# A change to a kernel

A Trainium2 kernel in raw Bass. Each change is traced through the code before it is run; then its result is given, and at the end why.

## The inputs

From the reference program:

~~~python
D_MODEL = 1024
BATCH = 1
SEQ = 128
DEPTH = 2
DEC_BATCH = 1
DEC_SEQ = 256
PAST_LEN = 128
GRID_W = 64
N_Q_HEADS = 8
N_KV_HEADS = 2
GQA_GROUP = N_Q_HEADS // N_KV_HEADS
HEAD_DIM = 64
AXIS_DIM = HEAD_DIM // 2
ATTN_WIDTH = N_Q_HEADS * HEAD_DIM
KV_WIDTH = N_KV_HEADS * HEAD_DIM
ROPE_THETA = 10000.0
Q_BLOCK = 128
HGRN_HEADS = 4
HGRN_K = 128
HGRN_V = 128
HGRN_WIDTH = HGRN_HEADS * HGRN_K
HGRN_CHUNK = 64
N_EXPERTS = 16
N_GROUPS = 4
EXPERTS_PER_GROUP = N_EXPERTS // N_GROUPS
TOP_K = 2
D_FF = 512
EPS = 1e-6
IN_WIDTHS = (ATTN_WIDTH, KV_WIDTH, KV_WIDTH, HGRN_WIDTH, HGRN_WIDTH, HGRN_WIDTH, HGRN_WIDTH, HGRN_WIDTH, D_MODEL, D_MODEL)
IN_COLS = ATTN_WIDTH + 2 * KV_WIDTH + 5 * HGRN_WIDTH + 2 * D_MODEL
kernel_name = 'hybrid_gqa_hgrn2_moe_diffusion_step'
F32 = jnp.float32
_drawn_inputs = setup_inputs
def setup_inputs(seed: int = 0) -> dict:
    key = jax.random.key(seed)
    ks = jax.random.split(key, 32)
    def nrm(k, shape, scale=1.0):
        return jax.random.normal(k, shape, F32) * scale
    return {
        'x_prompt': nrm(ks[0], (BATCH, SEQ, D_MODEL)),
        'x_sample': nrm(ks[1], (DEC_BATCH, DEC_SEQ, D_MODEL)),
        'cache_k': nrm(ks[2], (DEC_BATCH, DEPTH, N_KV_HEADS, PAST_LEN, HEAD_DIM)),
        'cache_v': nrm(ks[3], (DEC_BATCH, DEPTH, N_KV_HEADS, PAST_LEN, HEAD_DIM)),
        'state_fwd': nrm(ks[4], (DEC_BATCH, DEPTH, HGRN_HEADS, HGRN_K, HGRN_V), 0.5),
        'state_bwd': nrm(ks[5], (DEC_BATCH, DEPTH, HGRN_HEADS, HGRN_K, HGRN_V), 0.5),
        'c': nrm(ks[6], (DEC_BATCH, D_MODEL)),
        'c_ctx': nrm(ks[7], (D_MODEL,)),
        'norm1_w': 1.0 + nrm(ks[8], (DEPTH, D_MODEL), 0.02),
        'norm2_w': 1.0 + nrm(ks[9], (DEPTH, D_MODEL), 0.02),
        'w_mod': nrm(ks[10], (DEPTH, D_MODEL, 6 * D_MODEL), 0.5 * D_MODEL ** -0.5),
        'b_mod': nrm(ks[11], (DEPTH, 6 * D_MODEL), 0.02),
        'w_in': nrm(ks[12], (DEPTH, D_MODEL, IN_COLS), D_MODEL ** -0.5),
        'q_norm_w': 1.0 + nrm(ks[13], (DEPTH, HEAD_DIM), 0.02),
        'k_norm_w': 1.0 + nrm(ks[14], (DEPTH, HEAD_DIM), 0.02),
        'hgrn_lb_fwd': 1.0 + nrm(ks[15], (DEPTH, HGRN_WIDTH), 0.1),
        'hgrn_lb_bwd': 1.0 + nrm(ks[16], (DEPTH, HGRN_WIDTH), 0.1),
        'hgrn_norm_w': 1.0 + nrm(ks[17], (DEPTH, HGRN_V), 0.02),
        'w_br_attn': nrm(ks[18], (DEPTH, ATTN_WIDTH, D_MODEL), ATTN_WIDTH ** -0.5),
        'w_br_hgrn': nrm(ks[19], (DEPTH, HGRN_WIDTH, D_MODEL), HGRN_WIDTH ** -0.5),
        'w_out': nrm(ks[20], (DEPTH, D_MODEL, D_MODEL), D_MODEL ** -0.5),
        'w_router': nrm(ks[21], (D_MODEL, N_EXPERTS), D_MODEL ** -0.5),
        'b_router': nrm(ks[22], (N_EXPERTS,), 0.01),
        'w_exp_gate': nrm(ks[23], (DEPTH, N_EXPERTS, D_MODEL, D_FF), D_MODEL ** -0.5),
        'w_exp_up': nrm(ks[24], (DEPTH, N_EXPERTS, D_MODEL, D_FF), D_MODEL ** -0.5),
        'w_exp_down': nrm(ks[25], (DEPTH, N_EXPERTS, D_FF, D_MODEL), D_FF ** -0.5),
    }
def setup_inputs(seed=0):
    import zlib
    import numpy as np
    out = dict(_drawn_inputs(seed))
    spreads = {}
    factors = {'cache_k': 3.142,
     'state_fwd': 8.0,
     'state_bwd': 8.0,
     'norm1_w': 2.798,
     'q_norm_w': 8.0,
     'k_norm_w': 2.86,
     'hgrn_norm_w': 4.239}
    for name, (base, spread) in spreads.items():
        noise = np.random.default_rng([zlib.crc32(name.encode()), seed]).standard_normal(out[name].shape)
        drawn = base * np.exp(spread * noise) if base else spread * noise
        out[name] = __import__('jax').numpy.asarray(drawn.astype(out[name].dtype))
    for name, factor in factors.items():
        out[name] = (out[name] * factor).astype(out[name].dtype)
    return out
~~~

## The kernel

This version passes the check below. Parts that the changes do not touch are left out, as marked.

~~~python
from contextlib import ExitStack
import numpy as np
import concourse.bass as bass
from concourse import mybir
F32 = mybir.dt.float32
I32 = mybir.dt.int32
U8 = mybir.dt.uint8
ALU = mybir.AluOpType
ACT = mybir.ActivationFunctionType
AX = mybir.AxisListType
P = 128
D = 1024
KC = D // P
NT = 3
TOK = NT * P
DEPTH = 2
NQ, NKV, HD = 8, 2, 64
HH, HK = 4, 128
SEG = HH * NT
NE, NG, EPG = 16, 4, 4
FF = 512
BLK = 64
EPS = 1e-6
GRID_W = 64
ROPE_THETA = 10000.0
MAX_EXTRA = 12
# ... lines 27 to 33 stand in the diff
MOD_LEV = 8
COL_MODS = [0, 1, 2, 3, 12, 13, 14, 15]
ROW_MODS = [m for m in range(DEPTH * MODS) if m not in COL_MODS]
def mix_units(L):
    lev = [("mod", MOD_LEV * (L + 1) + j) for j in range(KC)]
    units = [("mod", m) for m in range(MOD_FIRST)] if L == 0 else []
    for kind in ("q", "kv", "hq", "ff", "fb", "i", "g"):
        units.append((kind, 0))
        if L == 0 and kind in MOD_BEHIND:
            units += [("mod", MOD_BEHIND[kind] + i) for i in range(2)]
# ... lines 44 to 74 left out
            + [("wo", n) for n in range(2 * NT)])
GROUPS = [groups(L) for L in range(DEPTH)]
ALL_GROUPS = [(L, g) for L in range(DEPTH) for g in GROUPS[L]]
GROUP_NO = {lg: n for n, lg in enumerate(ALL_GROUPS)}
def unit_slots(L):
    slots, held = [], [0] * MIX_SLOTS
    for n, u in enumerate(MIX_UNITS[L]):
        s = (n if L == 0 else (n + 3) % MIX_SLOTS) if n < MIX_SLOTS else held.index(min(held))
        held[s] = GROUP_NO[L, last_group(u)]
        slots.append(s)
# ... lines 85 to 91 stand in the diff
ATT_STEPS = 4 * NT
ATT_AT = {g: k for k, g in enumerate([("hq", 3)] + [("ff", h) for h in range(HH)] + [("fb", h) for h in range(HH)]
                                     + [("i", t) for t in range(NT)] + [("g", 0), ("g", 1)])}
NLEV = 7
LEV_STEPS = NLEV + 1
LEV_TILES = LEV_STEPS * NT
O_BANK = (6, 7, 2)
SMALL_LOADS = 16 * 9
# ... lines 100 to 105 stand in the diff
    c = np.zeros((P, NCONST), np.float32)
    c[:, C_ID:C_ID + P] = np.eye(P)
    c[:, C_TRI:C_TRI + P] = np.triu(np.ones((P, P)), 1)
    c[:, C_ONE:C_ONE + P] = 1.0
    c[:, C_IOTA:C_IOTA + BLK] = np.arange(BLK)
    c[:, C_E64:C_E64 + NE] = BLK * np.arange(NE)
    c[:, C_OB:C_OB + NE] = (NE - 1) * BLK - BLK * np.arange(NE)
    c[:, C_BEFORE:C_BEFORE + 16] = np.tril(np.ones((4, 4)), -1).reshape(-1)
    for cnd in range(2):
        c[16 * cnd::32, C_SEL + 16 * cnd:C_SEL + 16 * (cnd + 1)] = 1.0
# ... lines 116 to 124 left out
    masks = np.zeros((P, LEV_STEPS, P), np.uint8)
# ... lines 126 to 131 left out
def build(nc, a, o):
    y_prompt, y_sample, new_k, new_v, new_sf, new_sb = o
    mod_scr = nc.dram_tensor("mod_scr", [DEPTH, 2, 6 * D], F32, kind="Internal").ap()
    y_scr = nc.dram_tensor("y_scr", [YROWS, D], F32, kind="Internal").ap()
    x_scr = nc.dram_tensor("x_scr", [XROWS, D], F32, kind="Internal").ap()
    with ExitStack() as ctx:
        def sb(name, shape, dt=F32):
            return ctx.enter_context(nc.sbuf_tensor(name, shape, dt))
        def sem(name):
            return ctx.enter_context(nc.semaphore(name))
# ... lines 142 to 144 left out
        hT_gen = sb("hT_gen", [P, KC * TOK + 9240])
# ... lines 146 to 171 left out
        nov = sb("nov", [1, NE], I32)
# ... lines 173 to 175 left out
        iota = const[:, C_IOTA:C_IOTA + BLK]
        S = ring[:, 4:6, :].rearrange("p a b -> p (a b)")
# ... lines 178 to 201 left out
        St_out = kg[0][:, 0:1024].rearrange("p (d h v) -> p d h v", d=2, h=HH)
        St2 = kg[1][:, 0:1024].rearrange("p (d h v) -> p d h v", d=2, h=HH)
        mergedT = hrow[:, :, :].rearrange("p t c -> p (t c)").rearrange("p (j t) -> p j t", j=KC)
        mergedS = S[:, 0:KC * TOK].rearrange("p (j t) -> p j t", j=KC)
        gs = E[0][:, 0:768].rearrange("p (b t) -> p b t", b=2)
        wo_tmp = W[0][:, 0:1024].rearrange("p (b c) -> p b c", b=2)
        weights = [ring[:, s, :] for s in range(6)] + [MB, hT_gen[:, 0:4096], rows_nw[:, :]]
        off = [4096 - KC * TOK]
        def g(n):
            off[0] += n
# ... lines 212 to 226 stand in the diff
        rlog = y_o[:, 0:TOK]
        sc, sel, rank, top, oh0, oh1, selm, pos, t48, idxa = [g(NT * NE) for _ in range(10)]
        cmp1, cmp2 = gsil[:, 0:192], actb[:, 0:192]
        gsum, grank, gb = g(12), g(12), g(12)
        cnt, novf, ovs, ob = g(16), g(16), g(16), g(16)
        idxf, wsum, wrec = g(6), g(NT), g(NT)
        results = gen[:, 0:2 * NT * D].rearrange("p (t c d) -> p t c d", t=NT, c=2)
        zeros = S[:, 7936:8192]
        pG = [ctx.enter_context(nc.psum_tensor(f"pG{i}", [P, 512], F32)) for i in range(2)]
        pS = ctx.enter_context(nc.psum_tensor("pS", [P, 2, 512], F32))
        pX = [ctx.enter_context(nc.psum_tensor(f"pX{i}", [P, 512], F32)) for i in range(4)]
        bank = [pG[0][:, :], pG[1][:, :], pS[:, 0, :], pS[:, 1, :]] + [x[:, :] for x in pX]
# ... lines 239 to 317 left out
        rt_log = sem("rt_log")
        rt_logv = sem("rt_logv")
        rt_T = sem("rt_T")
        rt_sc = sem("rt_sc")
        rt_sel = sem("rt_sel")
        rt_pos = sem("rt_pos")
        route_ready = sem("route_ready")
        e_P = sem("e_P")
        e_gather = sem("e_gather")
# ... lines 327 to 333 stand in the diff
        e_xT = sem("e_xT")
        e_gate = sem("e_gate")
        e_up = sem("e_up")
        e_silu = sem("e_silu")
        e_act = sem("e_act")
        e_aTp = sem("e_aTp")
# ... lines 340 to 346 stand in the diff
        v_dma = sem("v_dma")
        y_all = sem("y_all")
        yg_in = [sem(f"yg_in{t}") for t in range(NT)]
        x_done = sem("x_done")
        dve_own = sem("dve_own")
        pool_own = sem("pool_own")
        out_done = sem("out_done")
        block = ctx.enter_context(nc.Block())
        def loads_before(L, s):
            return sum(SLOT_LOADS[l][s] + EXPERT_LOADS[s] for l in range(L))
# ... lines 357 to 385 left out
        def bc(ap, shape, axis):
            return ap.unsqueeze(axis).broadcast_to(shape)
        @block.sync
        def _(sp):
# ... lines 390 to 398 left out
            def unit(L, name):
                s = UNIT_SLOT[L][UNIT_NO[L][name]]
                kind, i = name
                dst = ring[:, s, :].rearrange("p (k n) -> p k n", k=KC)
                if kind == "mod":
                    c0 = 512 * (i % MODS)
                    src = a["w_mod"][i // MODS].rearrange("(k p) n -> p k n", p=P)[:, :, c0:c0 + 512]
                elif kind == "wba" or kind == "wbh":
                    dst = ring[:, s, :].rearrange("p (k n) -> p k n", k=4)
# ... lines 408 to 410 left out
                else:
                    width = 256 if kind == "kv" else 512
                    c0 = COL0[name]
                    dst = dst[:, :, 0:width]
                    src = a["w_in"][L].rearrange("(k p) n -> p k n", p=P)[:, :, c0:c0 + width]
                sp.dma_start(dst, src).then_inc(landed[s], 16)
            def expert(L, e, s0, part):
                if part < 2:
                    src = a[("w_exp_gate", "w_exp_up")[part]][L, e, :, :].rearrange("(p k) n -> p (k n)", p=P)
                    dst = weights[s0 + part]
                else:
                    src = a["w_exp_down"][L, e, :, :].rearrange("(a p c) n -> p a (c n)", a=2, p=P)
                    dst = weights[s0 + part].rearrange("p (a m) -> p a m", a=2)
                return sp.dma_start(dst, src).then_inc(landed[s0 + part], 16)
            def count_further(e):
                sp.reg_add(ov, ov, sp.value_load(nov[0:1, bass.ds(e, 1)], min_val=0, max_val=5))
            def further_done(e, gate_and_up=False):
                count_further(e)
                sp.wait_ge(v_pe, sp.snap(ov) * 4 + (V0 - 2 if gate_and_up else V0))
            for L in range(DEPTH):
                for n, name in enumerate(MIX_UNITS[L]):
                    if n >= MIX_SLOTS:
# ... lines 433 to 451 stand in the diff
                                         bc(zeros, [P, 4, 256], 1)).then_inc(x_zero, 16)
                        sp.dma_start(x_scr[XROWS - BLK:XROWS, :].rearrange("p (a c) -> p a c", a=4),
                                     bc(zeros[0:BLK, :], [BLK, 4, 256], 1)).then_inc(x_zero, 16)
                for slot in FIRST_EXPERTS[L]:
                    if slot < MIX_SLOTS:
                        last = max(n for n in range(NU[L]) if UNIT_SLOT[L][n] == slot)
                        sp.wait_ge(group, gno(L, last_group(MIX_UNITS[L][last])) + 1)
# ... lines 459 to 465 stand in the diff
                sp.wait_ge(h_ready, NT * (2 * L + 2))
                expert(L, 2, 6, 0)
                sp.wait_ge(rt_log, L + 1)
                expert(L, 2, 6, 1)
                sp.wait_ge(route_ready, L + 1)
                sp.wait_ge(e_gather, 2 * (L + 1))
                sp.wait_ge(x_put, 16 * 2 * NT * (L + 1))
# ... lines 473 to 500 stand in the diff
                sp.wait_ge(x_done, NT * (DEPTH - 1) + t + 1)
                sp.dma_start(y_sample[0, (t - 1) * P:t * P, :], xs[:, t, :]).then_inc(out_done, 16)
            sp.wait_ge(out_done, 16 * NT)
            sp.wait_ge(st_stored, 16 * 2 * DEPTH)
            sp.wait_ge(kv_stored, 16 * 2 * DEPTH)
        @block.gpsimd
        def _(pool):
            own = [0]
            def link(ins):
# ... lines 510 to 514 left out
            def load_mod(L, v, dst, s):
                for cnd in range(2):
                    src = mod_scr[L, cnd:cnd + 1, v * D:(v + 1) * D]
                    pool.dma_start(modb[:, dst, cnd, :], src.broadcast_to([P, D])).then_inc(s, 16)
            def mean_root(s, n, stat0, width, done):
                pool.wait_ge(s, n)
                return pool.tensor_tensor(stat[:, stat0:stat0 + width], stat[:, stat0:stat0 + width],
                                          half[:, 0:width], ALU.pow).then_inc(done, 1)
# ... lines 523 to 525 left out
            for L in range(DEPTH):
                for t in range(NT):
                    mean_root(ms_done, 2 * NT * L + t + 1, t, 1, rstd_done)
                if L == 0:
                    pool.wait_ge(landed[3], 16)
                    for n, (dst, name, w) in enumerate(((qnw, "q_norm_w", HD), (knw, "k_norm_w", HD), (hnw, "hgrn_norm_w", HK))):
                        for l in range(DEPTH):
                            pool.dma_start(dst[:, l, :], a[name][l:l + 1, :].broadcast_to([P, w])).then_inc(small_in, 16)
# ... lines 534 to 545 left out
                for n in range(2 * NT):
# ... lines 547 to 554 left out
                    link(pool.tensor_tensor(x, x, bc(stat[:, r0:r0 + heads], [P, heads, HD], 2), ALU.mult))
                    last = pool.tensor_tensor(x, x, bc(w, [P, heads, HD], 1), ALU.mult)
                    if t > 0:
# ... lines 558 to 564 left out
                        pool.tensor_tensor(A, x, bc(cos, [P, heads, HD], 1), ALU.mult)
                        for b in range(2):
                            last = pool.tensor_tensor(B5[:, :, :, b, :], x5[:, :, :, 1 - b, :],
                                                      bc(sin[:, :, b, :], [P, heads, 2, 16], 1), ALU.mult)
# ... lines 569 to 590 left out
                for d, dst in ((0, E[0]), (1, W[0])):
                    pool.wait_ge(lv_mm, LEV_TILES * L + NT * (LEV_STEPS - 1 + d))
                    end = Cs[d][:, :, 128:129].broadcast_to([P, SEG, P])
                    pool.tensor_tensor(dst.rearrange("p (s t) -> p s t", s=SEG), end, Cs[d][:, :, 1 - d:129 - d],
                                       ALU.subtract).then_inc(fin_D, 1)
                for t in range(NT):
                    pool.wait_ge(sg_mul, NT * L + t + 1)
                    s4 = sg[:, t, :].rearrange("p (h v) -> p h v", h=HH)
                    pool.tensor_tensor(s4, s4, bc(hnw[:, L, :], [P, HH, HK], 1), ALU.mult).then_inc(sg_ready, 1)
# ... lines 600 to 606 left out
                pool.wait_ge(st_ready, 4 * (L + 1))
                load_mod(L, 3, 0, mods_in)
                load_mod(L, 4, 1, mods_in)
                for t in range(NT):
                    mean_root(ms_done, NT * (2 * L + 1) + t + 1, t, 1, rstd_done)
                pool.wait_ge(x_mid, 2 * NT * (L + 1))
                load_mod(L, 5, 2, gate_in)
                pool.wait_ge(x_zero, X0)
                pool.wait_ge(route_ready, L + 1)
                for t in range(NT):
                    for c in range(2):
                        pool.indirect_dma_start(x_scr[:, :], bass.IndirectOffsetOnAxis(ap=idx[:, c, t:t + 1], axis=0),
                                                hrow[:, t, :], None).then_inc(x_put, 16)
                pool.wait_ge(y_all, L + 1)
                for t in range(NT):
                    for c in range(2):
                        pool.indirect_dma_start(results[:, t, c, :], None, y_scr[:, :],
                                                bass.IndirectOffsetOnAxis(ap=idx[:, c, t:t + 1], axis=0)
                                                ).then_inc(yg_in[t], 16)
        @block.scalar
        def _(act):
            def sync_group(L, name):
                act.wait_ge(group, gno(L, name) + 1)
                return bank[gno(L, name) % 2]
# ... lines 631 to 636 stand in the diff
            act.activation(lbe[:, 1:3, :], lbe[:, 1:3, :], ACT.Exp).then_inc(lb_ready, 1)
            act.wait_ge(landed[0], 16)
            act.dma_start(xs[:, 0, :], a["x_prompt"][0]).then_inc(x_in, 16)
            act.dma_start(xs[:, 1:3, :], a["x_sample"][0].rearrange("(t p) c -> p t c", p=P)).then_inc(x_in, 16)
            further = act.alloc_register("act_further")
            further_l = act.alloc_register("act_further_layer")
            act.reg_mov(further, 0)
            def mod_copy(L, m):
                ps = sync_group(L, ("mod", m))
                if m - 2 in COL_MODS:
# ... lines 647 to 650 left out
            def mod_store(L, m):
# ... lines 652 to 655 left out
                for cnd in range(2):
                    dst = mod_scr[m // MODS, cnd:cnd + 1, 512 * (m % MODS):512 * (m % MODS + 1)]
                    act.dma_start(dst, mod_parts(m)[r + 16 * cnd:r + 16 * cnd + 1, :]).then_inc(mod_stored[m % 2], 16)
# ... lines 659 to 669 left out
            def scale_y(L, t):
                act.wait_ge(yg_in[t], 32 * (L + 1))
# ... lines 672 to 697 left out
            def att(L, k):
                if k < ATT_STEPS:
                    nk = P if k % NT == 0 else 3 * P
                    c0 = 80 + 8 * (k % 2)
# ... lines 702 to 704 left out
                    for u in range(2):
                        act.activation(prob[:, k % 2, u, 0:nk], bank[2 + u][:, 0:nk], ACT.Exp,
                                       bias=stat[:, c0 + 2 + u:c0 + 3 + u], scale=float(HD) ** -0.5,
                                       accum_out=stat[:, c0 + 4 + u:c0 + 5 + u]).then_inc(at_exp, 1)
# ... lines 709 to 720 left out
            for L in range(DEPTH):
# ... lines 722 to 798 left out
                for d in range(2):
                    dst = (new_sf, new_sb)[d][0, L].rearrange("h k v -> k h v")
                    act.dma_start(dst, St_out[:, d, :, :]).then_inc(st_stored, 16)
# ... lines 802 to 811 left out
                        act.wait_ge(merged, KC * L + j - 1)
                    act.activation(gs[:, j % 2, :], ps[:, 0:TOK], ACT.Sigmoid).then_inc(gh_ready, 1)
                norm2(L)
                act.wait_ge(rt_T, L + 1)
                act.activation(sc, bank[3][:, 0:NT * NE], ACT.Sigmoid).then_inc(rt_sc, 1)
                for hf in range(2):
                    act.wait_ge(e_gather, 2 * L + hf + 1)
                    act.copy(xT01[:, :, 4 * hf:4 * hf + 4, :],
                             bank[4 * hf].rearrange("p (k e s) -> p e k s", k=4, e=2)).then_inc(e_xT01, 1)
# ... lines 821 to 850 stand in the diff
                                              x_scr[bass.ds(row + BLK, BLK), 512 * hf:512 * (hf + 1)]).then_inc(xo_got, 16)
                            act.wait_ge(v_dve, b * 4 + 5)
                            for hf in range(2):
                                act.dma_start(y_scr[bass.ds(row, BLK), 512 * hf:512 * (hf + 1)],
# ... lines 855 to 869 stand in the diff
                for t in range(2 if L + 1 < DEPTH else NT):
                    scale_y(L, t)
        @block.vector
        def _(dve):
            own = [0]
            def link(ins):
                own[0] += 1
                ins.then_inc(dve_own, 1)
                dve.wait_ge(dve_own, own[0])
# ... lines 879 to 883 left out
            dve.sem_inc(e_act, 1)
            dve.sem_inc(v_dve, 1)
            dve.memset(half[:, :], -0.5)
            dve.memset(brow[:, :, :], 0.0)
            dve.memset(zeros, 0.0).then_inc(zeroed, 1)
            dve.wait_ge(prow_T, 1)
            for cnd in range(2):
                ins = dve.tensor_copy(cst[:, :, cnd, :], bc(bank[2][:, 8 * cnd:8 * cnd + 8], [P, KC, 16], 2))
# ... lines 892 to 921 left out
            def mod_cols(m):
                l, v, k0 = m // MODS, m % MODS // 2, 4 * (m % 2)
                ps = sync_group(0, ("mc", m))[:, 0:8].rearrange("p (k c) -> p k c", c=2)
                dst = modT[:, l, v, k0:k0 + 4, :]
                if v == 0:
                    ins = dve.tensor_copy(dst, ps)
                else:
                    ins = dve.scalar_tensor_tensor(dst, ps, 1.0, bc(nwT[:, l, k0:k0 + 4], [P, 4, 2], 2),
# ... lines 930 to 947 left out
            def combine(L, t, part):
                y0, y1 = results[:, t, 0, :], results[:, t, 1, :]
                if part == 0:
                    dve.wait_ge(yg_in[t], 32 * (L + 1))
# ... lines 952 to 966 left out
            def att(L, k):
                if k < ATT_STEPS:
                    nk = P if k % NT == 0 else 3 * P
                    c0 = 80 + 8 * (k % 2)
                    dve.wait_ge(at_scores, ATT_STEPS * L + k + 1)
                    link(dve.tensor_reduce(stat[:, c0:c0 + 2], pS[:, :, 0:nk], AX.X, ALU.max))
                    dve.tensor_scalar(stat[:, c0 + 2:c0 + 4], stat[:, c0:c0 + 2], -float(HD) ** -0.5, None,
                                      ALU.mult).then_inc(at_max, 1)
                    dve.wait_ge(at_exp, 2 * (ATT_STEPS * L + k + 1))
                    link(dve.reciprocal(stat[:, c0 + 6:c0 + 8], stat[:, c0 + 4:c0 + 6]))
                    for u in range(2):
                        x = prob[:, k % 2, u, 0:nk]
                        ins = dve.tensor_scalar(x, x, stat[:, c0 + 6 + u:c0 + 7 + u], None, ALU.mult)
# ... lines 980 to 1005 left out
            def lev_mask(L, s):
                if s >= 0:
                    for t in range(NT):
# ... lines 1009 to 1013 left out
                        dve.copy_predicated(A4, bc(masks[:, s, :], [P, HH, P], 1),
# ... lines 1015 to 1019 left out
            def fin(L, i, dst, src):
                dve.wait_ge(fin_E, 4 * L + i + 1)
                dve.tensor_tensor(dst, dst, src, ALU.mult).then_inc(fin_W, 1)
# ... lines 1023 to 1026 left out
            further = dve.alloc_register("dve_further")
            dve.reg_mov(further, 0)
            for L in range(DEPTH):
# ... lines 1030 to 1145 left out
                for t in range(NT):
# ... lines 1147 to 1149 left out
                    link(dve.tensor_tensor(o4, bank[O_BANK[t]].rearrange("p (h v) -> p h v", h=HH),
                                           bc(stat[:, 64 + 4 * t:68 + 4 * t], [P, HH, HK], 2), ALU.mult))
# ... lines 1152 to 1175 left out
                def xT_view(dst):
                    return dst.rearrange("p (a c) s -> p c a s", a=2)
                def xT_src(b):
                    return bank[b].rearrange("p (c a s) -> p c a s", c=4, a=2)
                def pairs(x):
                    return x.rearrange("p (q c) -> p q c", c=2)
                def by_pairs(x):
                    return x.rearrange("p (c q) -> p q c", c=2)
                def aT_dst(dst):
                    return dst.rearrange("p (a c) s -> p c a s", a=2)
# ... lines 1186 to 1193 left out
                def ranks(out, x, n):
# ... lines 1195 to 1203 left out
                    link(dve.tensor_tensor(b3, b3, bc(before, [P, n, 16], 1), ALU.mult))
                    link(dve.tensor_tensor(cmp1[:, 0:16 * n], cmp1[:, 0:16 * n], cmp2[:, 0:16 * n], ALU.add))
                    link(dve.tensor_reduce(out.rearrange("p (n j) -> p n j", j=4), a4, AX.X, ALU.add))
                link(dve.tensor_tensor(t3(sel), t3(sc), bc(br[:, :], [P, NT, NE], 1), ALU.add))
# ... lines 1208 to 1212 left out
                gbb = bc(gb, [P, NT * NG, 4], 2)
# ... lines 1214 to 1232 left out
                link(dve.tensor_tensor(Pm[:, :, :, :], iota.unsqueeze(1).unsqueeze(1).broadcast_to([P, NT, 2, BLK]),
                                       posm[:, :, 0:2].unsqueeze(3).broadcast_to([P, NT, 2, BLK]),
                                       ALU.is_equal))
                dve.sem_inc(e_P, 1)
                link(dve.tensor_scalar(novf, cnt, float(BLK), None, ALU.is_gt))
                for b in range(2, TOK // BLK):
                    link(dve.scalar_tensor_tensor(novf, cnt, float(BLK * b), novf, ALU.is_gt, ALU.add))
                dve.tensor_copy(nov[:, :], novf[0:1, :])
                link(dve.tensor_tensor_scan(ovs, ones[:, 0:NE], novf, 0.0, ALU.mult, ALU.add))
                link(dve.tensor_tensor(ovs, ovs, novf, ALU.subtract))
                link(dve.scalar_tensor_tensor(ob, ovs, float(BLK), const[:, C_OB:C_OB + NE], ALU.mult, ALU.add))
                link(dve.scalar_tensor_tensor(t3(idxa), t3(pos), float(BLK), bc(ob, [P, NT, NE], 1),
                                              ALU.is_ge, ALU.mult))
                link(dve.tensor_tensor(idxa, idxa, pos, ALU.add))
                link(dve.tensor_tensor(t3(idxa), t3(idxa), bc(const[:, C_E64:C_E64 + NE], [P, NT, NE], 1), ALU.add))
                for c, oh in enumerate((oh0, oh1)):
                    link(dve.tensor_tensor(t48, idxa, oh, ALU.mult))
                    link(dve.tensor_reduce(idxf[:, NT * c:NT * (c + 1)], t3(t48), AX.X, ALU.add))
# ... lines 1251 to 1257 stand in the diff
                                      ALU.mult).then_inc(e_act, 1)
# ... lines 1259 to 1275 stand in the diff
                            dve.wait_ge(v_pe, b * 4 + 7)
# ... lines 1277 to 1288 stand in the diff
                combine(DEPTH - 1, t, 1)
        @block.tensor
        def _(pe):
            def transpose(out, in_, n=P):
                return pe.transpose(out, in_, ident[0:n, 0:n])
            def unit_in(L, name):
                s, n = landed_n(L, name)
                pe.wait_ge(landed[s], n)
                if name[0] in ("wba", "wbh"):
# ... lines 1298 to 1350 left out
            def cols(L, name, w, c0, src, nk):
                ps = start_group(L, name)
                for k in range(nk):
                    ins = pe.matmul(ps[:, 0:TOK], w[:, k, c0:c0 + P], src[:, k, :], start=(k == 0), stop=(k == nk - 1))
                finish_group(ins)
            def norm_turn(n, t):
                pe.wait_ge(h_ready, NT * n + t + 1)
                for hf in range(2):
                    for c in range(4):
                        k = 4 * hf + c
                        ins = transpose(bank[2 + 2 * t + hf][:, P * c:P * (c + 1)], hrow[:, t, P * k:P * (k + 1)])
                    ins.then_inc(hT_made, 1)
            def idle_products(n, b):
                for _ in range(n):
# ... lines 1365 to 1426 left out
            def block64(dst_gate, dst_up, x, wg, wu):
                last = []
                for dst, w in ((dst_gate, wg), (dst_up, wu)):
                    if w is None:
                        continue
                    for k in range(KC):
                        for hf in range(2):
                            ins = pe.matmul(dst[64 * hf:64 * hf + 64, 0:256], x[:, k, :], w[:, k, 256 * hf:256 * (hf + 1)],
                                            start=(k == 0), stop=(k == KC - 1))
                    last.append(ins)
                return last[-1]
            def gather01(dst, hf):
                for k in range(4):
                    for t in range(NT):
                        ins = pe.matmul(dst[:, P * k:P * (k + 1)], hrow[:, t, P * (4 * hf + k):P * (4 * hf + k + 1)],
                                        Pm[:, t, :, :].rearrange("p e s -> p (e s)"), start=(t == 0), stop=(t == NT - 1))
                return ins
            def down64(dst, x, w):
                for k in range(4):
                    for hf in range(2):
                        ins = pe.matmul(dst[64 * hf:64 * hf + 64, :], x[:, k, :], w[:, k, 512 * hf:512 * (hf + 1)],
                                        start=(k == 0), stop=(k == 3))
                return ins
            def turn(dst, src, n, c0=0):
                for c in range(c0, n):
                    ins = transpose(dst[:, P * c:P * (c + 1)], src[:, P * c:P * (c + 1)])
                return ins
            further = pe.alloc_register("pe_further")
            pe.reg_mov(further, 0)
            pe.sem_inc(v_pe, V0)
# ... lines 1457 to 1460 left out
            for L in range(DEPTH):
# ... lines 1462 to 1488 left out
                for t in range(NT):
                    pe.wait_ge(qk_ready, 2 * NT * L + t + 1)
                    turn(bank[2 + t], Q[:, t, :], 4).then_inc(qk_T, 1)
# ... lines 1492 to 1557 left out
                for t in range(NT):
                    pe.wait_ge(o_ready, NT * L + t + 1)
                    turn(bank[3 + t], orow[:, t, :], 4).then_inc(o_T, 1)
# ... lines 1561 to 1597 left out
                        ins = pe.matmul(bank[4][:, NE * t:NE * (t + 1)], ones, selm[:, NE * tt:NE * (tt + 1)],
                                        start=(i == 0), stop=(t == NT and i == NT - 1))
                    if t < NT:
                        ins = pe.matmul(bank[4][:, NE * t:NE * (t + 1)], tri, selm[:, NE * t:NE * (t + 1)],
                                        start=(t == 0), stop=True)
                ins.then_inc(rt_pos, 1)
                pe.wait_ge(e_P, L + 1)
                for i in range(2):
                    bank_read(gno(L, GROUPS[L][-1]) - i)
                for hf in range(2):
# ... lines 1608 to 1616 stand in the diff
                    pe.wait_ge(e_silu, n + 1)
                    block64(bank[2], None, xT[b], wg, None).then_inc(e_gate, 1)
                    pe.wait_ge(landed[s0 + 1], landed_e(L, s0 + 1, nth))
# ... lines 1620 to 1659 stand in the diff
_OUTS = [(1, P, D), (1, 2 * P, D), (1, DEPTH, NKV, P, HD), (1, DEPTH, NKV, P, HD),
         (1, DEPTH, HH, HK, HK), (1, DEPTH, HH, HK, HK)]
def kernel(**inputs):
    import numpy as _np
    import concourse.bacc as _bacc
    from concourse import mybir as _mybir
    from concourse.bass_utils import run_bass_kernel_spmd as _run
    nc = _bacc.Bacc("TRN2", target_bir_lowering=False, num_devices=1)
    arrays, aps = {}, {}
    def given(name, a):
# ... lines 1670 to 1680 left out
~~~

## The check

Each version is built for the chip and then run in the instruction-level simulator with its race detector on. The run must end, and the outputs must be finite and agree with the reference within bounds. A version can fail by a data race, a semaphore race, a deadlock, NaN or inf, wrong values, a read of memory that it has not written, or a refusal by the build. The simulator fills memory that was never written with NaN and refuses most reads of bytes that still belong to an earlier tile. The race detector takes semaphore waits and drains, with what follows from them, as order. Queue order serves between TensorE's matmuls and transposes, except in the row-tile case below; on another engine it does not order a compute instruction's write after an earlier compute instruction's read, whatever the distance. It also counts as data races, when nothing orders them, two engines on one PSUM bank and 32-partition quadrant, reads included; two matmuls from different row tiles of one tiling mode into one bank and quadrant; and two Pool instructions in which different Q7 cores both read or both write the same 16 partitions, the cores being counted from each operand's start partition. A wait on an engine's compute instruction covers its earlier compute instructions. Most reads of SBUF or PSUM bytes last written under another tensor's name are refused, padding included.

## Change 1, to the kernel above

~~~diff
--- before.py
+++ after.py
@@ -27,7 +27,8 @@
 YROWS = (NE + MAX_EXTRA) * BLK
 XROWS = YROWS + BLK
 FAR = 10000.0
-NLOAD = NE - 2
+NLOAD = NE - 1
+YS = [(NE + 2 - b) // 3 for b in range(3)]
 MODS = 12
 MOD_FIRST = 4
 MOD_BEHIND = {"hq": 4, "fb": 6}
@@ -85,7 +86,7 @@
     return slots, held
 UNIT_SLOT = [unit_slots(L)[0] for L in range(DEPTH)]
 SLOT_LOADS = [[UNIT_SLOT[L].count(s) for s in range(9)] for L in range(DEPTH)]
-EXPERT_LOADS = [8] * 3 + [7] * 3 + [1] * 3
+EXPERT_LOADS = [6] * 3 + [5] * 6
 FIRST_EXPERTS = [sorted(range(MIX_SLOTS), key=lambda s: unit_slots(L)[1][s]) + [4, 5] for L in range(DEPTH)]
 def held_before(L, n):
     return max(i for i in range(n) if UNIT_SLOT[L][i] == UNIT_SLOT[L][n])
@@ -100,6 +101,7 @@
 X0 = 16 * (XROWS // P + 1)
 Y0 = 16 * (MAX_EXTRA * BLK // P) // 3
 V0 = 3
+YB = [Y0, Y0, 1]
 C_ID, C_TRI, C_ONE, C_IOTA, C_E64, C_OB, C_BEFORE, C_COS, C_SIN, C_SEL = 0, 128, 256, 384, 448, 464, 480, 496, 624, 752
 NCONST = 784
 def shape_constants():
@@ -212,15 +214,13 @@
             assert off[0] <= 9240
             return gen[:, off[0] - n:off[0]]
         Pm = g(NT * 2 * BLK).rearrange("p (t e s) -> p t e s", t=NT, e=2)
-        xrow = [g(512) for _ in range(2)]
+        xrow = [g(512) for _ in range(3)]
         xT01 = g(2 * KC * BLK).rearrange("p (e k s) -> p e k s", e=2, k=KC)
-        xT = [xT01[:, e] for e in range(2)]
+        xT = [xT01[:, 0], xT01[:, 1], g(KC * BLK).rearrange("p (k s) -> p k s", k=KC)]
         gsil, actb = g(256), g(256)
         aT = g(256).rearrange("p (k s) -> p k s", k=4)
-        ysb = [g(512) for _ in range(2)]
+        ysb = [g(512) for _ in range(3)]
         xrow_o = g(512)
-        xT_o = g(512).rearrange("p (k s) -> p k s", k=KC)
-        gsil_o, act_o = g(256), g(256)
         aT_o = g(256).rearrange("p (k s) -> p k s", k=4)
         y_o = g(512)
         posm = g(NT * NE).rearrange("p (t e) -> p t e", t=NT)
@@ -327,7 +327,7 @@
         e_xT01 = sem("e_xT01")
         x_zero = sem("x_zero")
         x_put = sem("x_put")
-        x_got = [sem("x_got0"), sem("x_got1")]
+        x_got = [sem(f"x_got{b}") for b in range(3)]
         xo_first = sem("xo_first")
         xo_got = sem("xo_got")
         e_xTp = sem("e_xTp")
@@ -340,7 +340,7 @@
         e_aT = sem("e_aT")
         e_down = sem("e_down")
         e_y = sem("e_y")
-        e_ydma = [sem("e_ydma0"), sem("e_ydma1")]
+        e_ydma = [sem(f"e_ydma{b}") for b in range(3)]
         v_pe = sem("v_pe")
         v_dve = sem("v_dve")
         v_act = sem("v_act")
@@ -433,19 +433,19 @@
                         sp.wait_ge(group, gno(L, last_group(MIX_UNITS[L][held_before(L, n)])) + 1)
                     elif L > 0:
                         if n == 0:
-                            sp.wait_ge(e_down, L * NE - 1)
-                            further_done(NE - 2)
-                        if n == 2:
-                            sp.wait_ge(yg_in[NT - 1], 32 * L)
+                            sp.wait_ge(e_down, L * NE - 2)
+                            further_done(NE - 3)
                         if n == 1:
                             sp.wait_ge(e_down, L * NE)
+                            count_further(NE - 2)
                             further_done(NE - 1)
+                            sp.wait_ge(yg_in[NT - 1], 32 * L)
                     unit(L, name)
                     if (L, name) == (0, ("ff", 0)):
                         sp.wait_ge(zeroed, 1)
                         for i, r in enumerate(range(NE * BLK, YROWS, P)):
                             sp.dma_start(y_scr[r:r + P, :].rearrange("p (a c) -> p a c", a=4),
-                                         bc(zeros, [P, 4, 256], 1)).then_inc((*e_ydma, v_dma)[i % 3], 16)
+                                         bc(zeros, [P, 4, 256], 1)).then_inc((*e_ydma[0:2], v_dma)[i % 3], 16)
                     if (L, name) == (0, ("wo", 1)):
                         for r in range(0, XROWS - BLK, P):
                             sp.dma_start(x_scr[r:r + P, :].rearrange("p (a c) -> p a c", a=4),
@@ -459,7 +459,7 @@
                     elif slot == MIX_SLOTS:
                         sp.wait_ge(x_mid, 2 * NT * (L + 1))
                         if L == 0:
-                            for s in (*e_ydma, v_dma):
+                            for s in (*e_ydma[0:2], v_dma):
                                 sp.wait_ge(s, Y0)
                             sp.wait_ge(x_zero, X0)
                     expert(L, slot // 3, 3 * (slot // 3), slot % 3)
@@ -473,28 +473,25 @@
                 if L > 0:
                     sp.wait_ge(y_all, L)
                     sp.wait_ge(e_xTp, NLOAD * L)
-                for row, dst, s in ((NE, xrow_o, xo_first), (2, xrow[0], x_got[0]), (3, xrow[1], x_got[1])):
+                for row, dst, s in ((NE, xrow_o, xo_first), *((e, xrow[e % 3], x_got[e % 3]) for e in (2, 3, 4))):
                     for hf in range(2):
                         sp.dma_start(dst[BLK * hf:BLK * (hf + 1), :],
                                      x_scr[row * BLK:(row + 1) * BLK, 512 * hf:512 * (hf + 1)]).then_inc(s, 16)
                 expert(L, 2, 6, 2)
-                def behind(p, c0, c):
-                    n, e, s0 = p * 2 + c0, p * 2 + c, 3 * ((c + 1) % 2)
-                    sp.wait_ge(e_gate, p * 2 + (L * NE + c0 + 1))
+                def behind(p, c):
+                    n, e, s0 = p * 3 + c, p * 3 + (c + 3), 3 * (c % 3)
+                    sp.wait_ge(e_gate, p * 3 + (L * NE + c + 1))
                     further_done(n, gate_and_up=True)
                     expert(L, e, s0, 0)
-                    sp.wait_ge(e_up, p * 2 + (L * NE + c0 + 1))
+                    sp.wait_ge(e_up, p * 3 + (L * NE + c + 1))
                     expert(L, e, s0, 1)
-                    sp.wait_ge(e_down, p * 2 + (L * NE + c0 + 1))
+                    sp.wait_ge(e_down, p * 3 + (L * NE + c + 1))
                     sp.wait_ge(v_pe, sp.snap(ov) * 4 + V0)
                     expert(L, e, s0, 2)
-                behind(0, 0, 3)
-                behind(0, 1, 4)
-                count_further(2)
-                with sp.Fori(1, 6) as p:
-                    behind(p, 1, 3)
-                    behind(p, 2, 4)
-                behind(6, 1, 3)
+                behind(0, 0)
+                with sp.Fori(0, 4) as p:
+                    for c in range(1, 4):
+                        behind(p, c)
             sp.wait_ge(x_done, NT * (DEPTH - 1) + 1)
             sp.dma_start(y_prompt[0], xs[:, 0, :]).then_inc(out_done, 16)
             for t in range(1, NT):
@@ -631,6 +628,7 @@
             act.sem_inc(e_silu, 1)
             act.sem_inc(e_y, 1)
             act.sem_inc(xo_got, 1)
+            act.sem_inc(e_ydma[2], 1)
             act.wait_ge(setup_in, 16 * 6)
             act.activation(prow[0:16, :], prow[0:16, :], ACT.Silu).then_inc(prow_silu, 1)
             act.wait_ge(lb_ready, 1)
@@ -821,30 +819,30 @@
                 act.wait_ge(route_ready, L + 1)
                 act.reg_mov(further_l, 0)
                 def expert_of(p, c, load=True):
-                    n = p * 2 + (L * NE + c)
-                    b = c % 2
+                    n = p * 3 + (L * NE + c)
+                    b = c % 3
                     act.wait_ge(e_gate, n + 1)
                     act.wait_ge(e_act, n + 1)
                     act.activation(gsil, bank[2][:, 0:256], ACT.Silu).then_inc(e_silu, 1)
                     act.wait_ge(e_down, n + 1)
-                    act.wait_ge(e_ydma[b], p * 32 + ((c // 2 + L * NE // 2) * 32 + Y0))
+                    act.wait_ge(e_ydma[b], p * 32 + ((c // 3 + L * YS[b]) * 32 + YB[b]))
                     act.copy(ysb[b], bank[1]).then_inc(e_y, 1)
                     act.wait_ge(e_y, n + 2)
                     for hf in range(2):
-                        act.dma_start(y_scr[bass.ds(p * (2 * BLK) + c * BLK, BLK), 512 * hf:512 * (hf + 1)],
+                        act.dma_start(y_scr[bass.ds(p * (3 * BLK) + c * BLK, BLK), 512 * hf:512 * (hf + 1)],
                                       ysb[b][BLK * hf:BLK * (hf + 1), :]).then_inc(e_ydma[b], 16)
                     if load:
-                        act.wait_ge(e_xTp, p * 2 + (NLOAD * L + c))
+                        act.wait_ge(e_xTp, p * 3 + (NLOAD * L + c))
                         for hf in range(2):
-                            act.dma_start(xrow[1 - b][BLK * hf:BLK * (hf + 1), :],
-                                          x_scr[bass.ds(p * (2 * BLK) + (c + 3) * BLK, BLK),
-                                                512 * hf:512 * (hf + 1)]).then_inc(x_got[1 - b], 16)
-                    more = act.value_load(nov[0:1, bass.ds(p * 2 + c, 1)], min_val=0, max_val=5)
+                            act.dma_start(xrow[(b + 1) % 3][BLK * hf:BLK * (hf + 1), :],
+                                          x_scr[bass.ds(p * (3 * BLK) + (c + 4) * BLK, BLK),
+                                                512 * hf:512 * (hf + 1)]).then_inc(x_got[(b + 1) % 3], 16)
+                    more = act.value_load(nov[0:1, bass.ds(p * 3 + c, 1)], min_val=0, max_val=5)
                     with act.If(more > 0):
                         with act.Fori(0, more):
                             b = act.snap(further)
                             act.wait_ge(v_pe, b * 4 + 5)
-                            act.activation(gsil_o, bank[6][:, 0:256], ACT.Silu).then_inc(v_act, 1)
+                            act.activation(gsil, bank[6][:, 0:256], ACT.Silu).then_inc(v_act, 1)
                             row = act.snap(further_l, min_val=0, max_val=MAX_EXTRA - 1) * BLK + NE * BLK
                             for hf in range(2):
                                 act.dma_start(xrow_o[BLK * hf:BLK * (hf + 1), :],
@@ -855,15 +853,14 @@
                                               y_o[BLK * hf:BLK * (hf + 1), :]).then_inc(v_dma, 16)
                             act.reg_add(further, further, 1)
                             act.reg_add(further_l, further_l, 1)
-                for c in range(3):
-                    expert_of(0, c, c > 0)
-                with act.Fori(0, 5) as p:
-                    expert_of(p, 3)
-                    expert_of(p, 4)
-                for p, c in ((5, 3), (5, 4), (6, 3)):
-                    expert_of(p, c, False)
-                for j in range(2):
-                    act.wait_ge(e_ydma[j], 32 * (NE // 2) * (L + 1) + Y0)
+                expert_of(0, 0, False)
+                with act.Fori(0, 4) as p:
+                    for c in range(1, 4):
+                        expert_of(p, c)
+                for c in range(1, 4):
+                    expert_of(4, c, False)
+                for j in range(3):
+                    act.wait_ge(e_ydma[j], 32 * YS[j] * (L + 1) + YB[j])
                 act.wait_ge(v_dma, act.snap(further) * 32 + Y0)
                 act.wait_ge(xo_got, act.snap(further) * 32 + 1)
                 act.sem_inc(y_all, 1)
@@ -1251,7 +1248,7 @@
                 dve.tensor_copy(idx[:, :, :].rearrange("p c t -> p (c t)"), idxf).then_inc(route_ready, 1)
                 dve.wait_ge(route_ready, L + 1)
                 def expert_of(p, c, turned=True):
-                    n = p * 2 + (L * NE + c)
+                    n = p * 3 + (L * NE + c)
                     dve.wait_ge(e_up, n + 1)
                     dve.wait_ge(e_silu, n + 2)
                     dve.tensor_tensor(by_pairs(actb), pairs(bank[3][:, 0:256]), pairs(gsil),
@@ -1259,17 +1256,17 @@
                     dve.wait_ge(e_aTp, n + 1)
                     dve.tensor_copy(aT_dst(aT), aT_src(5)).then_inc(e_aT, 1)
                     if turned:
-                        dve.wait_ge(e_xTp, p * 2 + (NLOAD * L + c))
-                        dve.tensor_copy(xT_view(xT[1 - c % 2]), xT_src(4)).then_inc(e_xT, 1)
-                    more = dve.value_load(nov[0:1, bass.ds(p * 2 + c, 1)], min_val=0, max_val=5)
+                        dve.wait_ge(e_xTp, p * 3 + (NLOAD * L + c))
+                        dve.tensor_copy(xT_view(xT[(c + 1) % 3]), xT_src(4)).then_inc(e_xT, 1)
+                    more = dve.value_load(nov[0:1, bass.ds(p * 3 + c, 1)], min_val=0, max_val=5)
                     with dve.If(more > 0):
                         with dve.Fori(0, more):
                             b = dve.snap(further)
                             dve.wait_ge(v_pe, b * 4 + 4)
-                            dve.tensor_copy(xT_view(xT_o), xT_src(7)).then_inc(v_dve, 1)
+                            dve.tensor_copy(xT_view(xT[c % 3]), xT_src(7)).then_inc(v_dve, 1)
                             dve.wait_ge(v_pe, b * 4 + 5)
                             dve.wait_ge(v_act, b + 1)
-                            dve.tensor_tensor(by_pairs(act_o), pairs(bank[7][:, 0:256]), pairs(gsil_o),
+                            dve.tensor_tensor(by_pairs(actb), pairs(bank[7][:, 0:256]), pairs(gsil),
                                               ALU.mult).then_inc(v_dve, 1)
                             dve.wait_ge(v_pe, b * 4 + 6)
                             dve.tensor_copy(aT_dst(aT_o), aT_src(6)).then_inc(v_dve, 1)
@@ -1277,12 +1274,10 @@
                             dve.wait_ge(v_dma, b * 32 + Y0)
                             dve.tensor_copy(y_o, bank[7]).then_inc(v_dve, 1)
                             dve.reg_add(further, further, 1)
-                for c in range(3):
-                    expert_of(0, c, c > 0)
-                with dve.Fori(0, 6) as p:
-                    expert_of(p, 3)
-                    expert_of(p, 4)
-                expert_of(6, 3, False)
+                expert_of(0, 0, False)
+                with dve.Fori(0, 5) as p:
+                    for c in range(1, 4):
+                        expert_of(p, c)
             dve.wait_ge(gate_in, 16 * 4 * DEPTH)
             for t in range(NT):
                 combine(DEPTH - 1, t, 0)
@@ -1608,9 +1603,9 @@
                     gather01(bank[4 * hf], hf).then_inc(e_gather, 1)
                 pe.wait_ge(e_xT01, 2 * (L + 1))
                 def expert_of(p, c, turned=True):
-                    n = p * 2 + (L * NE + c)
-                    b = c % 2
-                    s0, nth = ((0, 0), (3, 0), (6, 0), (0, p + 1), (3, p + 1))[c]
+                    n = p * 3 + (L * NE + c)
+                    b = c % 3
+                    s0, nth = 3 * b, p + c // 3
                     wg, wu = (weights[s0 + i].rearrange("p (k n) -> p k n", k=KC) for i in range(2))
                     wd = weights[s0 + 2].rearrange("p (k n) -> p k n", k=4)
                     pe.wait_ge(landed[s0], landed_e(L, s0, nth))
@@ -1620,40 +1615,38 @@
                     pe.wait_ge(e_act, n + 1)
                     block64(None, bank[3], xT[b], None, wu).then_inc(e_up, 1)
                     if turned:
-                        pe.wait_ge(x_got[1 - b], p * 32 + (NLOAD // 2 * 32 * L + 32 * ((c + 1) // 2)))
-                        turn(bank[4], xrow[1 - b], 2)
+                        pe.wait_ge(x_got[(b + 1) % 3], p * 32 + 32 * (NLOAD // 3 * L + 1))
+                        turn(bank[4], xrow[(b + 1) % 3], 2)
                     pe.wait_ge(e_act, n + 2)
                     turn(bank[5], actb, 2).then_inc(e_aTp, 1)
                     if turned:
-                        turn(bank[4], xrow[1 - b], 4, 2).then_inc(e_xTp, 1)
+                        turn(bank[4], xrow[(b + 1) % 3], 4, 2).then_inc(e_xTp, 1)
                     pe.wait_ge(e_aT, n + 1)
                     pe.wait_ge(landed[s0 + 2], landed_e(L, s0 + 2, nth))
                     pe.wait_ge(e_y, n + 1)
                     down64(bank[1], aT, wd).then_inc(e_down, 1)
                     pe.wait_ge(route_ready, L + 1)
-                    more = pe.value_load(nov[0:1, bass.ds(p * 2 + c, 1)], min_val=0, max_val=5)
+                    more = pe.value_load(nov[0:1, bass.ds(p * 3 + c, 1)], min_val=0, max_val=5)
                     with pe.If(more > 0):
                         with pe.Fori(0, more):
-                            b = pe.snap(further)
+                            done = pe.snap(further)
                             pe.wait_ge(xo_first, 32 * (L + 1))
-                            pe.wait_ge(xo_got, b * 32 + 1)
-                            pe.wait_ge(v_dve, b * 4 + 1)
+                            pe.wait_ge(xo_got, done * 32 + 1)
+                            pe.wait_ge(v_dve, done * 4 + 1)
                             turn(bank[7], xrow_o, 4).then_inc(v_pe, 1)
-                            pe.wait_ge(v_dve, b * 4 + 2)
-                            block64(bank[6], bank[7], xT_o, wg, wu).then_inc(v_pe, 1)
-                            pe.wait_ge(v_dve, b * 4 + 3)
-                            turn(bank[6], act_o, 2).then_inc(v_pe, 1)
-                            pe.wait_ge(v_dve, b * 4 + 4)
+                            pe.wait_ge(v_dve, done * 4 + 2)
+                            block64(bank[6], bank[7], xT[b], wg, wu).then_inc(v_pe, 1)
+                            pe.wait_ge(v_dve, done * 4 + 3)
+                            turn(bank[6], actb, 2).then_inc(v_pe, 1)
+                            pe.wait_ge(v_dve, done * 4 + 4)
                             down64(bank[7], aT_o, wd).then_inc(v_pe, 1)
                             pe.reg_add(further, further, 1)
                     if turned:
-                        pe.wait_ge(e_xT, p * 2 + (NLOAD * L + c))
-                for c in range(3):
-                    expert_of(0, c, c > 0)
-                with pe.Fori(0, 6) as p:
-                    expert_of(p, 3)
-                    expert_of(p, 4)
-                expert_of(6, 3, False)
+                        pe.wait_ge(e_xT, p * 3 + (NLOAD * L + c))
+                expert_of(0, 0, False)
+                with pe.Fori(0, 5) as p:
+                    for c in range(1, 4):
+                        expert_of(p, c)
 _INS = ["x_prompt", "x_sample", "cache_k", "cache_v", "state_fwd", "state_bwd", "c", "c_ctx", "norm1_w", "norm2_w",
         "w_mod", "b_mod", "w_in", "q_norm_w", "k_norm_w", "hgrn_lb_fwd", "hgrn_lb_bwd", "hgrn_norm_w", "w_br_attn",
         "w_br_hgrn", "w_out", "w_router", "b_router", "w_exp_gate", "w_exp_up", "w_exp_down"]
~~~

### Trace

1. The hunks in order:
- `NLOAD` 14→15, `YS` added.
- `EXPERT_LOADS` becomes `[6]*3+[5]*6`.
- `YB` added.
- Generated area: third `xrow`, `xT`, `ysb`; `xT_o`, `gsil_o`, `act_o` removed.
- Third `x_got` and `e_ydma`.
- SP: waits at the start of layer 1, zero stores on `e_ydma[0:2]`, first row loads 2, 3, 4, and `behind` with period 3.
- Act: one `sem_inc` on `e_ydma[2]`, expert loop with period 3, `gsil` for further blocks.
- DVE: period 3, `xT[c % 3]`, `actb`, `gsil` for further blocks, last expert now turned.
- PE: weight slots `3 * b`, period 3, last expert now turned.

2. Space in `gen`, in floats. Start 1024; `Pm` to 1408; `xrow` to 2944; `xT01` to 3968; `xT[2]` to 4480; `gsil`, `actb` to 4992; `aT` to 5248; `ysb` to 6784; `xrow_o` to 7296; `aT_o` to 7552; `y_o` to 8064; `posm` to 8112; ten of 48 to 8592; 36 to 8628; 64 to 8692; 12 to 8704. This is within `assert off[0] <= 9240`. `results = gen[:, 0:2 * NT * D]` covers 0 to 6144, so it overlays `xrow`, all of `xT`, `gsil`, `actb`, `aT` and part of `ysb`.

3. Weights. Does each slot receive the right count? SP loads experts 0, 1, 2 first, then `behind(0,0)` loads 3, and p=0..3 with c=1..3 loads 4..15. Group 0 gets 0,3,..,15 (6); group 3 gets 1,..,13 (5); group 6 gets 2,..,14 (5). That equals `EXPERT_LOADS`. PE uses `nth = p + c // 3`: expert 1 gives 0, expert 3 (p=0,c=3) gives 1, expert 8 (p=2,c=2) gives 2, expert 15 (p=4,c=3) gives 5. The body of `landed_e` is left out. Overwriting waits on `e_gate`, `e_up`, `e_down` at n+1 and on `v_pe` for further blocks. Closed by those waits.

4. Slots 6 to 8 now hold weights until expert 14. Can the next layer write them early? Pool passes `pool.wait_ge(y_all, L + 1)` first, and no Pool write to them is printed between `x_mid` and that wait. Act and DVE reach the next layer behind `yg_in`. `y_all` follows `e_down` of expert 15, so expert 14's reads are complete. Closed for the printed lines.

5. SP at layer 1. `[4, 5]` appended to the mix slots, and `slot == MIX_SLOTS` for the next one, give four mix slots, so units 0 and 1 go to slots 3 and 0. Slot 3 was last used by expert 13: `e_down >= 14` covers it. Slot 0 was last used by expert 15: `e_down >= 16`. Further counts: `behind` counts 0..12, then 13, then 14 and 15. The moved `yg_in` wait depends only on completed experts, whose weights are already issued. No cycle.

6. `xrow`. SP loads rows 2, 3, 4 and Act at n=1..12 loads rows 5..16; each class gets five, or 160 counts per layer. PE at p=0,c=1 waits 32 on `x_got[2]` (row 2); at p=2,c=2 waits 96 on `x_got[0]` (row 9, third of 3,6,9); at p=4,c=3 waits 160 on `x_got[1]` (row 16, fifth of 4,7,10,13,16). Block 16 is rows 1024 to 1087 of 1856, zeroed or scattered. Act waits `e_xTp >= 3p + 15L + c` before refilling the class just turned, so two loads never share a semaphore in flight. Closed.

7. `ysb`. `YS` = [6,5,5]. Expert 0 waits 32 on `e_ydma[0]`; expert 2 waits 1 on `e_ydma[2]`, met by the `sem_inc`; expert 8 waits 2*32+1=65 after two stores; expert 15 waits 4*32+32+32=192 after five. The final waits are 224, 192 and 161. All match the stores plus the initial values. Act raises `e_ydma[2]` itself before its own stores. Closed.

8. Further blocks share buffers. `xT[c % 3]` is written by DVE after `v_pe >= b*4+4`, a PE instruction after both base products. `gsil` is rewritten by Act after `v_pe >= b*4+5`; that product waited for DVE's preceding copy, which follows the base multiply. Act then waits `v_dve >= b*4+5`, covering DVE's read before the next base `gsil`. `actb` is rewritten after the base `e_aTp`, and DVE waits `v_pe >= b*4+7` before leaving. Closed.

9. Expert 15 is now turned. PE turns row 16 into bank 4 and raises `e_xTp`. DVE then executes `dve.tensor_copy(xT_view(xT[(c + 1) % 3]), xT_src(4)).then_inc(e_xT, 1)` with c=3, writing `xT[1]` at `gen` 3456 to 3968. No expert 16 reads it. Its bytes lie within `results[:, 1, 1, :]`, which spans 3072 to 4096. Is this write complete before Pool's indirect DMA fills `results`?

10. DVE's order at n=15 is the `actb` multiply, `e_aT`, wait on `e_xTp`, then the `xT[1]` copy. PE waits for `e_aT >= n + 1`, not for this copy's `e_xT`, before `down64` and `e_down`. Its `pe.wait_ge(e_xT, ...)` comes after `down64`. Act needs `e_down`, copies `ysb`, stores, then waits on `e_ydma`, `v_dma`, `xo_got` and raises `y_all`. Pool waits for `y_all` and gathers. None of these covers the DVE copy: `e_aT` is an earlier DVE instruction, and a wait covers only what precedes it.

11. Could another wait close it? Act's `e_act >= n + 1` refers to expert 14. SP waits `e_down` only. `xo_got` and `v_dma` concern further blocks. If expert 15 has over 64 tokens, Act's `v_dve` wait in its further block does cover the copy; 768 assignments over 16 experts average 48, and both layers would need it. Before the change the last turned expert was 14, whose `e_xT` PE awaited before expert 15's work. PE's reads of `xrow[1]` precede `down64`, so only the DVE write is exposed. The DMA page of the Trainium skill makes the issuing engine's semaphore wait the ordering available to a DMA, and Pool's wait omits `e_xT`.

12. Bank 4 itself is safe: PE's final `e_xT` wait precedes its later writes. The counts and lifetimes in steps 3 to 8 hold. The ranked fault is the write-write race on `gen` 3456 to 3968 between DVE's copy for the nonexistent expert 16 and Pool's gather into `results`, first possible at the end of layer 0 and again in layer 1. It depends on the token count of expert 15, not on timing, for a detector that goes by waits. A data race is forecast.

Verdict before the run: it fails with a data race (chance of passing: 12 in 100).

### Result

The version failed with a data race.

~~~text
RaceCondition: Single-core race (core 0)
WRITE(hT_gen) without proper synchronization with prior op WRITE(hT_gen) which is DVE instruction #431, but this WRITE is only synchronized with DVE instructions through #430. The current op is SDMA packets on SWDGE queue 0 (qPoolDynamic) engines 0,1,2,3,4,5,6,7,8,9,10,11,12,13,14,15 (#34 on engine 0).
Prior Instruction I-3907 : DVE TensorCopy wait:S[e_xTp]>=R[DVE_tmp_3774] out=[dt.float32@hT_gen_set+6528:[[12312, 128], [64, 4], [256, 2], [1, 64]]] in=[dt.float32@pX0_set:[[512, 128], [1, 512]]]  update:S[e_xT]++1
Current Instruction I-837 :  PL DMACopy out=[dt.float32@hT_gen_set+6144:[[12312, 128], [1, 1024]]] in=[dt.float32@y_scr_set:[[1024, 1792], [1, 1024]], dt.int32@idx_set+4:[[6, 128], [1, 1]], R[Pool_last_index_835]] queue=qPoolDynamic mode=Copy oob_is_err=True cce_op=AluOpType.bypass single_packet=False ant_dge_precooked=False  update:S[yg_in1]+=16
~~~

## Trying a fix

Steps 9 to 11 found this: DVE #431, the copy from `pX0` to `hT_gen` 6528, races the Pool gather at 6144 on `yg_in1`. A repair must put `e_xT` behind `y_all`; Act's final waits serve every gather at once.

~~~diff
--- before.py
+++ after.py
@@ -864,4 +864,5 @@
                 act.wait_ge(v_dma, act.snap(further) * 32 + Y0)
                 act.wait_ge(xo_got, act.snap(further) * 32 + 1)
+                act.wait_ge(e_xT, NLOAD * (L + 1))
                 act.sem_inc(y_all, 1)
                 for t in range(2 if L + 1 < DEPTH else NT):
~~~

Experts 1 to 15 each raise `e_xT` once, so the layers end at 15 and 30, exactly `NLOAD * (L + 1)`. Pool's `y_all` wait then follows the last DVE copy. That copy needs only `e_xTp`, which PE raises before `down64`, so no cycle forms. The next layer's increments come after `y_all`. No space changes. What remains is a second fault behind left-out lines, such as the new lifetimes of slots 6 to 8 in layer 1. Chance of passing: 88 in 100.

The patched version passed the check.

The run confirms that `e_xT` was the missing order; it does not test the wait elsewhere, and the patched version was not run on a chip. The patch cures the fault; the useless copy stays, and `y_all` now also waits for it. "must put `e_xT` behind `y_all`" is false as worded: the wait on `e_xT` has to come before `y_all` is raised or before the gathers, and a wait on `e_xT` by Pool before the gathers would serve as well. "needs only `e_xTp`" is false: DVE's earlier waits on `e_up`, `e_silu` and `e_aTp` precede the copy too. All of those increments precede `down64`, so no cycle forms.

## Why change 1 failed

The rule comes from the stated check: a wait on an engine's compute instruction covers it and the earlier compute instructions on that engine, so a later DVE write stays unordered. Before the change expert 15 ran with `turned` false, so no DVE copy into the next expert's `xT` followed its `e_aT`. On a chip the DMA page likewise gives a semaphore wait as the ordering for DMAs. A late copy would corrupt gathered rows, but the stores' latency probably hides it; harm is unclear, not run.

The trace in hindsight. The forecast was right, by the real cause. Steps 9 and 10 decided it. Step 11 is false in "SP waits `e_down` only": SP also waits on `e_gate`, `e_up`, `v_pe` and `yg_in[NT - 1]`, none of which orders the last `xT[1]` copy before `y_all`, so the finding stands. Steps 3 and 4 rested partly on left-out lines: the body of `landed_e`, and other uses of slots 6 to 8. The patched version settles for the simulator the doubts about space, counts and shared buffers. The trace named no second fault.

To carry over. When a software-pipelined loop is made uniform so that its last trip also prepares a next item, find who waits for that final write before its bytes are reused under an overlapping view; a wait on the engine's preceding instruction does not cover it.
